# A change to a kernel

A Trainium2 kernel in Tile. Each change is traced through the code before it is run; then its result is given, and at the end why.

## The inputs

From the reference program:

~~~python
D_MODEL = 1024
BATCH = 1
SEQ = 1024
DEPTH = 1
NSA_HEADS = 8
NSA_KV_GROUPS = 2
NSA_HPG = NSA_HEADS // NSA_KV_GROUPS
NSA_HEAD_DIM = 64
NSA_WIDTH = NSA_HEADS * NSA_HEAD_DIM
KV_WIDTH = NSA_KV_GROUPS * NSA_HEAD_DIM
CMP_BLOCK = 32
CMP_STRIDE = 16
CMP_HIDDEN = 128
SEL_BLOCK = 64
SEL_TOPK = 16
WINDOW = 512
Q_BLOCK = 128
S5_GROUP = 16
S5_WIDTH = 512
S5_GROUPS = S5_WIDTH // S5_GROUP
S5_STATE = 64
DT_MIN = 1e-3
DT_MAX = 1e-1
D_FF = 2816
CONV_WIDTH = 3
COLS_Q = NSA_WIDTH
COLS_KV = 6 * KV_WIDTH
COLS_NSA_GATE = 3 * NSA_HEADS
COLS_S5 = S5_WIDTH
COLS_MERGE = 2 * D_MODEL
IN_COLS = COLS_Q + COLS_KV + COLS_NSA_GATE + COLS_S5 + COLS_MERGE
LN_EPS = 1e-5
NEG_INF = -1e30
SEL_FORCE = 1e9
kernel_name = 'hybrid_nsa_s5_convffn_deepnorm_adaln'
_first_inputs = setup_inputs
_narrow_inputs = setup_inputs
~~~

The reference program's inputs, by name, type and shape:

~~~text
x: float32 [1, 1024, 1024]
c: float32 [1, 1024]
w_ada: float32 [1, 1024, 6144]
b_ada: float32 [1, 6144]
w_in: float32 [1, 1024, 3864]
pe_ck: float32 [1, 32, 64]
w_ck1: float32 [1, 32, 64, 128]
w_ck2: float32 [1, 128, 64]
pe_cv: float32 [1, 32, 64]
w_cv1: float32 [1, 32, 64, 128]
w_cv2: float32 [1, 128, 64]
w_nsa_out: float32 [1, 512, 1024]
s5_a_re: float32 [1, 32, 64]
s5_a_im: float32 [1, 32, 64]
s5_b_re: float32 [1, 32, 64, 16]
s5_b_im: float32 [1, 32, 64, 16]
s5_c_re: float32 [1, 32, 16, 64]
s5_c_im: float32 [1, 32, 16, 64]
s5_d: float32 [1, 32, 16]
s5_log_dt: float32 [1, 32]
w_s5_glu: float32 [1, 512, 2048]
w_o: float32 [1, 1024, 1024]
ln1_g: float32 [1, 1024]
ln1_b: float32 [1, 1024]
w_up: float32 [1, 1024, 5632]
conv_w: float32 [1, 3, 5632]
conv_b: float32 [1, 5632]
w_down: float32 [1, 2816, 1024]
ln2_g: float32 [1, 1024]
ln2_b: float32 [1, 1024]
~~~

## The kernel

This version passes the check below. Parts that the changes do not touch are left out, as marked.

~~~python
import math
from contextlib import ExitStack
import concourse.bass as bass
import concourse.tile as tile
from concourse import mybir
from concourse._compat import with_exitstack
from concourse.masks import make_identity
F32 = mybir.dt.float32
F32R = mybir.dt.float32r
I32 = mybir.dt.int32
AF = mybir.ActivationFunctionType
OP = mybir.AluOpType
PSUM = bass.MemoryType.PSUM
P = 128
T = 1024
D = 1024
KD = D // P
NT = T // P
# ... lines 19 to 21 left out
DFF = 2816
NF = DFF // P
NEG = -1.0e30
EPS = 1.0e-5
ALPHA = 2.0 ** 0.25
# ... lines 27 to 33 left out
):
    nc = tc.nc
    V, A, G, TE, SP = nc.vector, nc.scalar, nc.gpsimd, nc.tensor, nc.sync
    cst = ctx.enter_context(tc.tile_pool(name="cst", bufs=1))
    sp = ctx.enter_context(tc.tile_pool(name="sp", bufs=1))
    pp = ctx.enter_context(tc.tile_pool(name="pp", bufs=1, space=PSUM))
    dp = ctx.enter_context(tc.tile_pool(name="dp", bufs=1, space=bass.MemoryType.DRAM))
    def ap(t, off, *dims):
        return bass.AP(tensor=t.tensor, offset=t.offset + off, ap=[list(d) for d in dims])
    def At(shape, dt=F32, name="a"):
        return sp.tile(shape, dt, name=name, tag="A", bufs=4)
    def Bt(shape, dt=F32, name="b"):
        return sp.tile(shape, dt, name=name, tag="B", bufs=20)
    def Ct(shape, dt=F32, name="c"):
        return sp.tile(shape, dt, name=name, tag="C", bufs=4)
    def mm(name="mm"):
        return pp.tile([P, 1024], F32, name=name, tag="mm", bufs=2)
    def ps(shape=(P, 512), name="ps"):
        return pp.tile(list(shape), F32, name=name, tag="ps", bufs=4)
    def st(shape, name, bufs=2, dt=F32):
        return sp.tile(shape, dt, name=name, tag=name, bufs=bufs)
    bc = lambda a, shape: a.to_broadcast(list(shape))
    class Stream:
# ... lines 57 to 59 left out
        def add(self, pieces, shape, eng=None, dest=None, raw_only=False, scale=None):
            self.specs.append((pieces, shape, eng, dest, raw_only, scale))
            return len(self.specs) - 1
        def load(self, upto):
            while self.nl < min(upto, len(self.specs)):
                pieces, shape, eng, dest, _, _ = self.specs[self.nl]
# ... lines 66 to 68 left out
                    r = sp.tile([P] + list(shape), F32, name="wr", tag="wr", bufs=3)
# ... lines 70 to 73 left out
        def split(self, upto):
            while self.ns < min(upto, len(self.specs)):
                i = self.ns
                _, shape, eng, dest, raw_only, scale = self.specs[i]
# ... lines 78 to 103 left out
    W = Stream()
    def colw(w, ncols, c0, n, k0=0, nk=8):
        return ap(w, k0 * P * ncols + c0, [ncols, P], [P * ncols, nk], [1, n])
    def mm3(po, wh, wl, rh, rl, start, stop, skip=False):
        TE.matmul(po, wh, rh, start=start, stop=False, skip_group_check=skip)
        TE.matmul(po, wh, rl, start=False, stop=False, skip_group_check=skip)
        TE.matmul(po, wl, rh, start=False, stop=stop, skip_group_check=skip)
    ident = cst.tile([P, P], F32, name="ident")
# ... lines 112 to 153 left out
        elif kind in "cC":
# ... lines 155 to 158 left out
        for _ in range(n_late(kind, n) if (kind, n) != ("n", 1) else 0):
# ... lines 160 to 198 left out
        V.tensor_scalar(v, var, EPS, None, op0=OP.add)
# ... lines 200 to 203 left out
        V.scalar_tensor_tensor(dst, t, 1.5, dst, op0=OP.add, op1=OP.mult)
# ... lines 205 to 215 left out
    mod = cst.tile([P, 4, 8], F32, name="mod")
# ... lines 217 to 237 left out
    for c0 in range(0, NT, 4):
# ... lines 239 to 314 left out
    bias_t = lambda: sp.tile([P, 2176], F32, name="bias", tag="bias", bufs=1)
# ... lines 316 to 330 left out
        for a, src in enumerate((s5_c_re, s5_c_im)):
# ... lines 332 to 376 left out
        V.tensor_scalar(nn, nn, MAGIC, None, op0=OP.subtract)
# ... lines 378 to 383 left out
        V.tensor_scalar(q, nn, 0.25, MAGIC, op0=OP.mult, op1=OP.add)
        V.tensor_scalar(q, q, MAGIC, None, op0=OP.subtract)
        V.scalar_tensor_tensor(q, q, -4.0, nn, op0=OP.mult, op1=OP.add)
        V.tensor_mul(z, q, q)
        V.tensor_scalar(nn, z, 2.5, None, op0=OP.is_gt)
        V.scalar_tensor_tensor(nn, z, 0.5, nn, op0=OP.is_lt, op1=OP.subtract)
        V.scalar_tensor_tensor(q, z, 1.0, q, op0=OP.is_equal, op1=OP.mult)
# ... lines 391 to 394 left out
        V.scalar_tensor_tensor(a1, a1, 1.0, ang, op0=OP.add, op1=OP.mult)
# ... lines 396 to 398 left out
        V.tensor_scalar(a2, a2, 1.0, None, op0=OP.add)
# ... lines 400 to 478 left out
    x1_d = dp.tile([T, D], F32, name="x1_d")
# ... lines 480 to 518 left out
    def s5_steps():
# ... lines 520 to 561 left out
        E = ret.pop()
        for q4 in range(4):
# ... lines 564 to 623 left out
            e0, e1 = E[:, 0], E[:, 1]
# ... lines 625 to 643 left out
            X = Bt([P, 2, 4, P], name="s5X")
# ... lines 645 to 650 left out
            Sc = E = e0 = e1 = None
            yield 2.9
            for g2 in range(2):
                pr = slice(64 * g2, 64 * g2 + 64)
                V.tensor_sub(X[0:64, g2, :, N2], r0[pr, 0, :, N1], r0[pr, 1, :, N1])
                V.tensor_add(X[64:128, g2, :, N2], r1[pr, 0, :, N1], r1[pr, 1, :, N1])
                yield 2.3
            r0 = r1 = None
            if q4 < 3:
                yield from S["make_E"](q4 + 1, ret)
                E = ret.pop()
            else:
                yield None
            Y = Bt([P, 8, 2, 4, 16], name="s5Y")
            for sh in range(2):
                py = ps(name="s5py")
                for s2 in range(2):
                    s = 2 * sh + s2
                    o = 256 * s2
                    for g2 in range(2):
                        c0 = slice(o + P * g2, o + P * g2 + P)
                        TE.matmul(py[:, c0], U[:, g2, s], Tt[:, g2, s], start=(s2 == 0 and g2 == 0), stop=False,
                                  skip_group_check=True)
                        TE.matmul(py[:, c0], X[:, g2, s], S["VB"][:, g2, s], start=False, stop=True, skip_group_check=True)
                pyr = py.rearrange("p (s g j h) -> p s g j h", s=2, g=2, j=8)
                for g2 in range(2):
                    for s2 in range(2):
                        A.activation(Y[:, :, g2, 2 * sh + s2], pyr[:, s2, g2], AF.Gelu_apprx_tanh)
            A.dma_start(ap(ys_d, q4 * 1024, [4096, P], [1, 1024]), Y.rearrange("p j g s h -> p (j g s h)"))
            U = Tt = X = Y = py = pyr = None
    S5_US, N_HAND = 6.0, 18
    block, debt = [0], [0.0]
    def s5_block(budget):
        debt[0] = max(debt[0] - budget, -budget)
        while debt[0] < 0:
            t = next(s5, 0)
            if t == 0:
                break
            if t is None:
# ... lines 690 to 694 left out
    def gemmT(p, wh, wl, rh, rl, K):
        for h in range(2):
            if h:
                s5_block(S5_US)
            c0 = slice(512 * h, 512 * h + 512)
            for k in range(K):
                mm3(p[:, c0], wh[:, k], wl[:, k], rh(k)[:, c0], rl(k)[:, c0], k == 0, k == K - 1)
    def late(v, k, hold={}):
# ... lines 703 to 705 left out
        if k < KD - 1:
            return
        acc = hold.pop(v)
# ... lines 709 to 713 left out
        SP.dma_start(br, ap(b_ada, v * D, [0, 1], [1, D]))
        for h in range(2):
            p = ps(name="grow")
            TE.matmul(p[0:1], ones[:, 0:1], acc[:, 512 * h:512 * h + 512], start=True, stop=True)
            V.tensor_add(br[:, 512 * h:512 * h + 512], br[:, 512 * h:512 * h + 512], p[0:1])
        SP.dma_start(gr_d[gi:gi + 1], br)
    sgs = {}
    def z_gate(m):
        wh, wl = W.get(zm_i[m])
# ... lines 723 to 727 left out
        gemmT(sgs[m], wh, wl, hH, hL, KD)
    late_n = [0]
    def late_steps(kind, n):
        for _ in range(n_late(kind, n)):
            late(*lateada[late_n[0]])
            late_n[0] += 1
    def z_out(m):
        sg = Bt([P, 1024], name="sg")
        A.activation(sg, sgs.pop(m), AF.Tanh, scale=0.5)
# ... lines 737 to 740 left out
    def raw_kv(a):
        pe = pe_ck if a == 0 else pe_cv
        per = Bt([32, 2, 64], name="per")
        SP.dma_start(per, ap(pe, 0, [64, 32], [0, 2], [1, 64]))
        wh, wl = W.get(kc_i[a])
        p = mm("kc")
        gemmT(p, wh, wl, hH, hL, KD)
        pt = ps(name="pet")
        TE.transpose(pt[:, 0:32], per.rearrange("p a d -> p (a d)"), ident[0:32, 0:32])
        peT = Bt([P, 32], name="peT")
        V.tensor_copy(peT, pt[:, 0:32])
        R = [Bt([P, 8, 2, 64], name="cR") for _ in range(2)]
        for g in range(2):
            raw = p[64 * g:64 * g + 64].rearrange("p (m r) -> p r m", r=16)
            for par in range(2):
                o = slice(64 * par, 64 * par + 64)
# ... lines 757 to 762 left out
        for ab in range(2):
            for q in range(2):
                t = Bt([P, 4, 2, P], F32R, name="cRs")
                src = R[ab][:, 4 * q:4 * q + 4].rearrange("p r g m -> p r (g m)")
                A.activation(t[:, :, 0], src, AF.Copy)
                V.tensor_sub(t[:, :, 1], src, t[:, :, 0].bitcast(F32))
                Rs[a].append(t)
    ph_ = {}
    def compress_mm(a, ab):
        if ab == 0:
            ph_[a] = ps((P, 256), name="ph")
        w1h, w1l = W.get(ck1_i[a, ab])
# ... lines 775 to 779 left out
    def compress(a):
        compress_mm(a, 1)
        ph = ph_.pop(a)
        w2 = w_ck2 if a == 0 else w_cv2
        w2r = Bt([P, 64], name="w2r")
        SP.dma_start(w2r, ap(w2, 0, [64, P], [1, 64]))
        Rs[a] = None
        hx, hy = Bt([P, 2, P], name="chx"), Bt([P, P], name="chy")
        A.activation(hx[:, 0], ph[:, 128:256], AF.Copy)
        V.tensor_add(hx[:, 0], ph[:, 0:128], hx[:, 0])
        A.activation(hx[:, 1], hx[:, 0], AF.Tanh, scale=0.5)
        V.scalar_tensor_tensor(hy, hx[:, 1], 1.0, hx[:, 0], op0=OP.add, op1=OP.mult)
        V.tensor_scalar(hy, hy, 0.5, None, op0=OP.mult)
        hh, hl = Bt([P, P], F32R, name="chh"), Bt([P, P], F32R, name="chl")
        A.activation(hh, hy, AF.Copy)
        V.tensor_sub(hl, hy, hh.bitcast(F32))
        w2h, w2l = Bt([P, 2, 64], F32R, name="w2h"), Bt([P, 2, 64], F32R, name="w2l")
        for d in range(2):
            A.activation(w2h[:, d], w2r, AF.Copy)
            V.tensor_sub(w2l[:, d], w2r, w2h[:, d].bitcast(F32))
        if a == 0:
            pk = ps((P, P), name="pkc")
            mm3(pk, w2h.rearrange("p a d -> p (a d)"), w2l.rearrange("p a d -> p (a d)"), hh, hl, True, True)
            pk3 = pk.rearrange("p (g n) -> p g n", g=2)
            for g in range(2):
                A.activation(KH[0, g][:, 0:64], pk3[:, g], AF.Copy)
                V.tensor_sub(KL[0, g][:, 0:64], pk3[:, g], KH[0, g][:, 0:64].bitcast(F32))
        else:
            pv = ps((P, P), name="pvc")
            for g in range(2):
                s = slice(64 * g, 64 * g + 64)
                mm3(pv[0:64, s], hh[:, s], hl[:, s], w2h[:, 0], w2l[:, 0], True, True, skip=True)
            pv3 = pv[0:64].rearrange("p (g d) -> p g d", g=2)
            A.activation(vcs[0:64, :, 0:64], pv3, AF.Copy)
            V.tensor_sub(vcs[0:64, :, 64:128], pv3, vcs[0:64, :, 0:64].bitcast(F32))
    Vs = []
    gate = cst.tile([P, NT, 24], F32, name="gate")
    any_c = cst.tile([P, 1], F32, name="any_c")
    G.memset(any_c, 1.0)
    G.affine_select(any_c, any_c, pattern=[[0, 1]], compare_op=OP.is_ge, fill=0.0, base=-31, channel_multiplier=1)
    def values(th):
        Vs.extend(Bt([P, 2, 2, 2, P], F32R, name="Vs") for _ in range(2))
        pn = [ps((P, 280), name="pn") for _ in range(4)]
        for kk, (k0, nk) in enumerate(((0, 3), (3, 3), (6, 2))):
            wh, wl = W.get(nat_i[th, kk])
            for k2 in range(nk):
                k = k0 + k2
                for i4 in range(4):
                    c0 = slice(P * (4 * th + i4), P * (4 * th + i4) + P)
                    TE.matmul(pn[i4], hH(k)[:, c0], wh[:, k2], start=(k == 0), stop=False)
                    TE.matmul(pn[i4], hH(k)[:, c0], wl[:, k2], start=False, stop=False)
                    TE.matmul(pn[i4], hL(k)[:, c0], wh[:, k2], start=False, stop=(k == 7))
        for i4 in range(4):
            i = 4 * th + i4
            v = Vs[i // 2][:, i % 2]
            src = pn[i4][:, 0:256].rearrange("p (s g d) -> p s g d", s=2, g=2)
            A.activation(v[:, :, :, 0:64], src, AF.Copy)
            V.tensor_sub(v[:, :, :, 64:128], src, v[:, :, :, 0:64].bitcast(F32))
            A.activation(gate[:, i], pn[i4][:, 256:280], AF.Tanh, scale=0.5)
        gs = gate[:, 4 * th:4 * th + 4]
        V.tensor_scalar(gs, gs, 0.5, 0.5, op0=OP.mult, op1=OP.add)
        if th == 0:
            V.tensor_scalar(gate[:, 0, 0:24:3], gate[:, 0, 0:24:3], any_c, None, op0=OP.mult)
    KH, KL = {}, {}
    Q = {}
    def keys(b):
        wh, wl = W.get(kq_i["k", b])
        p = mm("kT")
        gemmT(p, wh, wl, hH, hL, KD)
        for g in range(2):
            if b == 0:
                KH[b, g], KL[b, g] = Ct([P, 1088], F32R, name="kh"), Ct([P, 1088], F32R, name="kl")
                kh, kl = KH[b, g][:, 64:], KL[b, g][:, 64:]
            else:
                kh, kl = KH[b, g], KL[b, g] = Bt([P, 1024], F32R, name="kh"), Bt([P, 1024], F32R, name="kl")
            src = p[64 * g:64 * g + 64]
            own, oth = slice(64 * g, 64 * g + 64), slice(64 - 64 * g, 128 - 64 * g)
            A.activation(kh[own], src, AF.Copy)
            A.activation(kh[oth], src, AF.Copy)
            V.tensor_sub(kl[own], src, kh[own].bitcast(F32))
            V.tensor_sub(kl[oth], src, kh[own].bitcast(F32))
    def queries(m):
        wh, wl = W.get(kq_i["q", m])
        p = mm("qT")
        gemmT(p, wh, wl, hH, hL, KD)
        for hh in range(2):
            q = Bt([P, 1024], F32R, name="q")
            own, oth = slice(64 * hh, 64 * hh + 64), slice(64 - 64 * hh, 128 - 64 * hh)
            sc = 0.125 * 2.0 ** (2 * m + hh)
            A.activation(q[own], p[own], AF.Copy, scale=sc)
# ... lines 870 to 872 left out
    with tc.manual_schedule(engines={V.engine, A.engine, G.engine, TE.engine}):
# ... lines 874 to 881 left out
    assert next(s5, 0) == 0
# ... lines 883 to 887 left out
    W.over_raw = False
# ... lines 889 to 894 left out
    G.tensor_scalar(bias0, bias0, 0.5, 1.0, op0=OP.mult, op1=OP.mult)
    sel_ = lambda a, pat, base, cm: G.affine_select(a, a, pattern=pat, compare_op=OP.is_ge, fill=NEG, base=base,
# ... lines 897 to 905 left out
    def stage1(hp, i, res):
# ... lines 907 to 912 left out
        joint = i < NT - 1
        if (hp, i) in EARLY:
            ts = [Bt([P, 1024], name="Pm") for _ in range(i + 1)]
# ... lines 916 to 921 left out
        ng = st([P, 2, 3], "ng", 3)
        dn = st([P, 2, 3], "dn", 3)
        fc = st([P, 2, 3], "fc", 3)
# ... lines 925 to 927 left out
        for ii in range(2):
# ... lines 929 to 931 left out
            def cmp_min(pc):
                V.tensor_tensor_reduce(Pm[ii][:, CC:CC + 64], pc, bt[:, BCM + 64 * i:BCM + 64 * i + 64], scale=sl,
                                       scalar=3.0e38, op0=OP.add, op1=OP.min, accum_out=ng[:, ii, 0:1])
            p = mm("Ss")
            b0, o = (0, 64) if joint else (64, 0)
            for c0 in range(0, ns + o, 512):
                c1 = min(ns + o, c0 + 512)
                TE.matmul(p[:, c0:c1], lq, KC0[:, b0 + c0:b0 + c1], start=True, stop=False)
                TE.matmul(p[:, c0:c1], lq, KC1[:, b0 + c0:b0 + c1], start=False, stop=True)
            V.tensor_tensor_reduce(Pm[ii][:, 0:ns], p[:, o:o + ns], bt[:, 1024 - ns:1024], scale=sl, scalar=3.0e38,
                                   op0=OP.add, op1=OP.min, accum_out=ng[:, ii, 1:2])
            if joint:
                cmp_min(p[:, 0:64])
            yield
            p = mm("Sw")
            for c0 in range(0, nw, 512):
                c1 = min(nw, c0 + 512)
                TE.matmul(p[:, c0:c1], lq, KH[1, g][:, k0 + c0:k0 + c1], start=True, stop=False, skip_group_check=True)
                TE.matmul(p[:, c0:c1], lq, KL[1, g][:, k0 + c0:k0 + c1], start=False, stop=True, skip_group_check=True)
# ... lines 951 to 953 left out
            V.tensor_tensor_reduce(Pm[ii][:, CW:CW + nw], p[:, 0:nw], bt[:, BW + 640 - nw:BW + 640], scale=sl,
                                   scalar=3.0e38, op0=OP.add, op1=OP.min, accum_out=ng[:, ii, 2:3])
# ... lines 956 to 958 left out
            for br, c0, n in rng:
                A.activation(Pm[ii][:, c0:c0 + n], Pm[ii][:, c0:c0 + n], AF.Exp, bias=ng[:, ii, br:br + 1], scale=-1.0,
                             accum_out=dn[:, ii, br:br + 1])
            V.reciprocal(fc[:, ii], dn[:, ii])
# ... lines 963 to 965 left out
            yield
# ... lines 967 to 969 left out
    def stage2(hp, i, res):
# ... lines 971 to 975 left out
        items.append((CC, vcs[:, g]))
        if i % 2 == 0:
            accs[hp] = ps(name="oacc")
        acc = accs[hp]
        a0 = 256 * (i % 2)
        def flush(gr, ptile, first, last):
            nmm = 2 * len(gr)
            n = 0
            for hl in range(2):
                for w, (_, vt) in enumerate(gr):
                    n += 1
                    TE.matmul(acc[:, a0:a0 + 256], vt, ptile[:, hl, 256 * w:256 * w + 256],
                              start=(first and n == 1), stop=(last and n == nmm), skip_group_check=True)
        pend = []
        for gi in range(0, len(items), 2):
            gr = items[gi:gi + 2]
            p = ps(name="pT")
            wt = 256 * len(gr)
            for w, (c0, _) in enumerate(gr):
                for e in range(2):
                    o = 256 * w + P * e
                    TE.transpose(p[:, o:o + P], Pm[e][:, c0:c0 + P], ident)
            pt = Ptr[:, pt_n[0] % 4]
            pt_n[0] += 1
            A.activation(pt[:, 0, 0:wt], p[:, 0:wt], AF.Copy)
            V.tensor_sub(pt[:, 1, 0:wt], p[:, 0:wt], pt[:, 0, 0:wt].bitcast(F32))
            if len(pend) == 2:
                flush(*pend.pop(0), False)
            pend.append((gr, pt, gi == 0))
            yield
        while pend:
            flush(*pend.pop(0), len(pend) == 0)
        if i % 2 == 1:
# ... lines 1009 to 1012 left out
            tmp = sp.tile([64, 512], F32, name="otmp", tag="misc", bufs=2)
            A.activation(tmp, acc[64:128], AF.Copy)
# ... lines 1015 to 1018 left out
        if i == IORD[hp][-1]:
# ... lines 1020 to 1023 left out
            oT.pop((hp, "y"))
            Q[2 * hp] = Q[2 * hp + 1] = None
    def merge(a, na, b, nb):
        da = db = 0
        while da < na or db < nb:
            if db >= nb or (da < na and da * nb <= db * na):
                next(a, None)
                da += 1
            else:
                next(b, None)
                db += 1
        for _ in a:
            pass
        for _ in b:
            pass
    yr, yT = {}, []
    def load_y(kt):
        yr[kt] = Bt([P, 8, P], name="yr")
        for b in range(2):
            SP.dma_start(yr[kt][:, :, 64 * b:64 * b + 64],
                         ap(ys_d, (2 * (kt % 2) + b) * 1024 + (kt // 2) * 64, [4096, P], [128, 8], [1, 64]))
    def make_yT(kt):
        yh, yl = (Ct if kt < 2 else Bt)([P, 1024], F32R, name="yh"), Bt([P, 1024], F32R, name="yl")
        for jh in range(2):
            p = ps(name="pyT")
            for j4 in range(4):
                j = 4 * jh + j4
                TE.transpose(p[:, P * j4:P * j4 + P], yr[kt][:, j], ident)
            src = p.rearrange("p (j c) -> p j c", j=4)
            dst = lambda t: t.rearrange("p (c j) -> p j c", j=8)[:, 4 * jh:4 * jh + 4]
            A.activation(dst(yh), src, AF.Copy)
            V.tensor_sub(dst(yl), src, dst(yh).bitcast(F32))
        yr.pop(kt)
        yT.append((yh, yl))
    units = [(hp, i) for hp in range(NH // 2) for i in IORD[hp]]
    res = [dict() for _ in units]
    for n in range(AHEAD):
        for _ in stage1(*units[n], res[n]):
# ... lines 1062 to 1066 left out
    for n, u in enumerate(units):
# ... lines 1068 to 1071 left out
        else:
            for _ in s2:
                pass
        res[n].clear()
# ... lines 1076 to 1080 left out
    KH = KL = Q = Vs = Ptr = None
    def brow(dst, src, off):
        SP.dma_start(dst, ap(src, off, [0, P], [1, D]))
    b1, g1b = bias_t(), Bt([P, 1024], name="g1b")
    l1g, l1b = b1[:, 0:1024], b1[:, 1024:2048]
    brow(g1b, gr_d, 0)
    V.tensor_scalar(g1b, g1b, 0.5, None, op0=OP.mult)
    brow(l1g, ln1_g, 0)
    brow(l1b, ln1_b, 0)
    W.scales[0] = g1b
    mixF = [At([P, 8, 512], name="mixF") for _ in range(2)]
    sgs = {}
    def load_sg(d):
        if d < KD:
            ga, gb = Bt([P, 1024], name="ga"), Bt([P, 1024], name="gb")
            SP.dma_start(ga, zm_d[d])
            SP.dma_start(gb, zm_d[8 + d])
            sgs[d] = (ga, gb)
    def split_mix(i, khs=(0, 1)):
        for kh in khs:
            ms = Bt([P, 2, 4, P], F32R, "ms")
            src = mixF[i // 4][:, 4 * kh:4 * kh + 4, P * (i % 4):P * (i % 4) + P]
            A.activation(ms[:, 0], src, AF.Copy)
            G.tensor_sub(ms[:, 1], src, ms[:, 0].bitcast(F32))
            mss.setdefault(i, []).append(ms)
    mss = {}
    load_sg(0)
    wo = []
    for d in range(KD):
        ga, gb = sgs.pop(d)
        wa = W.get(p3_i[d][0])
# ... lines 1112 to 1115 left out
        wb = W.get(p3_i[d][1])
        load_sg(d + 1)
        V.scalar_tensor_tensor(ga, ga, 1.0, pa, op0=OP.add, op1=OP.mult)
        s2 = Ct([P, 1024], name="s2")
        for h in range(2):
            c0 = slice(512 * h, 512 * h + 512)
            pg = ps(name="zg2")
            for k in range(4):
                mm3(pg, wb[0][:, k], wb[1][:, k], yT[k][0][:, c0], yT[k][1][:, c0], k == 0, k == 3)
            A.activation(s2[:, c0], pg, AF.Tanh, scale=0.5)
            V.scalar_tensor_tensor(s2[:, c0], s2[:, c0], 1.0, pz[:, c0], op0=OP.add, op1=OP.mult)
            V.scalar_tensor_tensor(s2[:, c0], gb[:, c0], 1.0, s2[:, c0], op0=OP.add, op1=OP.mult)
            V.scalar_tensor_tensor(mixF[h][:, d], s2[:, c0], 0.5, ga[:, c0], op0=OP.mult, op1=OP.add)
        if 2 <= d < 6:
            wo.append(W.get(wo_i[d - 2]))
        if d == 5:
            split_mix(0, (0,))
    oT = yT = None
    wo += [W.get(i) for i in wo_i[4:]]
    h2s, ops, y0 = {}, {}, []
    OPA = (3, 5, 6, 7)
    def operand(j):
        if j in OPA:
            t = At([P, 2, 4, 512], F32R, "h2a")
# ... lines 1140 to 1146 stand in the diff
            if t is not None:
                pass
# ... lines 1149 to 1196 stand in the diff
            set_operand(j, q, a, b, op, V, V, c0, c1, a if j != 2 else None)
    def ln_scale(src):
        m = st([P, 2], "lnm")
        rs = st([P, 1], "lnr")
        nm = st([P, 1], "lnn")
        stats(m, src)
        rsqrt(rs, m[:, 1:2], 1)
        V.scalar_tensor_tensor(nm, m[:, 0:1], -1.0, rs, op0=OP.mult, op1=OP.mult)
        return m, rs, nm
    def ln_affine(dst, src, gm, bt):
        mv_ = st([P, 2], "lnm")
        rs = st([P, 1], "lnr")
        stats(mv_, src)
        V.scalar_tensor_tensor(dst, src, mv_[:, 0:1], gm, op0=OP.subtract, op1=OP.mult)
        rsqrt(rs, mv_[:, 1:2], 1)
        V.scalar_tensor_tensor(dst, dst, rs, bt, op0=OP.mult, op1=OP.add)
    def normalize(dst, src, split=False):
        m, rs, nm = ln_scale(src)
        if split:
# ... lines 1216 to 1221 stand in the diff
        if tag == "B":
            return Bt([P, 2, 4, P], F32R, name=name)
        return sp.tile([P, 2, 4, P], F32R, name=name, tag=tag, bufs=2)
    lo, hi = slice(0, 512), slice(512, 1024)
    f32 = lambda t: t.bitcast(F32)
    class Pair:
        def __init__(self, f):
            self.f, self.w, self.bank, self.taken, self.t, self.cv = f, {}, {}, set(), None, {}
            self.e = V if f < 2 else G
            self.c1 = W.get(up_i[f][0], ahead=1 if f < 2 else 3, split=1)
        def low(self):
            self.c0 = W.get(up_i[self.f][1], ahead=1 if self.f < 1 else 3, split=1)
        def plain(self, es):
            w = self.w
            if 1 in es:
                self.t12 = wtile("wh", "uh"), wtile("wl", "ul")
            h, l = self.t12
            for e in es:
                src = self.c1[:, 4:8] if e else self.c0[:, 0:4]
                A.activation(h[:, e], src, AF.Copy)
# ... lines 1242 to 1263 stand in the diff
            self.less_hi(es)
            self.less_lo(es)
        def cross_add(self):
            self.us1 = sp.tile([P, 4, P], F32, name="us1", tag="misc", bufs=2)
            V.tensor_add(self.us1, self.c0[:, 0:4], self.c1[:, 4:8])
        def cross_hl(self):
            t, us1 = wtile("C", "u1"), self.us1
            A.activation(t[:, 0], us1, AF.Copy)
            self.e.tensor_sub(t[:, 1], us1, f32(t[:, 0]))
# ... lines 1273 to 1280 stand in the diff
            A.activation(h, t, AF.Copy)
            self.e.tensor_sub(l, t, f32(h))
            self.w[6], self.w[7] = (h[:, 0], l[:, 0]), (h[:, 1], l[:, 1])
            self.us2 = None
# ... lines 1285 to 1293 stand in the diff
            if bk in "YZ" and "Y" not in self.bank:
                p = mm("up")
                self.bank["Y"], self.bank["Z"] = p[:, 0:512], p[:, 512:]
            elif bk not in self.bank:
                self.bank[bk] = ps(name="up" + bk)
            po = self.bank[bk][:, c]
            wh, wl = self.w[j] if part == 0 else self.w.pop(j)
            for q in range(4):
                h, l = (t[:, c] for t in ops[j][q])
                TE.matmul(po, wh[:, q], h, start=(q == 0 and j not in (3, 4, 7)), stop=False, skip_group_check=True)
                TE.matmul(po, wh[:, q], l, start=False, stop=False, skip_group_check=True)
                TE.matmul(po, wl[:, q], h, start=False, stop=(q == 3), skip_group_check=True)
            if take and self.f < 2 and j in (1, 2, 5):
                self.take(j, c)
        def take(self, j, c=slice(0, 512)):
            t, r = self.parts()
            po = self.bank["Z" if j == 2 else "Y" if j == 5 else "X"][:, c]
            if j == 1:
                V.tensor_sub(r, po, t)
            elif 7 - j in self.taken:
                V.tensor_add(t[:, c], po, t[:, c])
            else:
                A.activation(t[:, c], po, AF.Copy)
            self.taken.add(j)
        def tap0(self, e, half, src):
            if e not in self.cv:
                self.cv[e] = Bt([P, 1024], name="cv")
            m = self.f + NF * e
            A.activation(self.cv[e][:, half], src, AF.Identity, bias=cw[:, 3, m:m + 1], scale=cw[:, 2, m:m + 1])
        def taps(self, e, half, src):
            m, dst, c = self.f + NF * e, self.cv[e], half.start
            for d in (1, 2):
                V.scalar_tensor_tensor(dst[:, c + d:c + 512], src[:, 0:512 - d], cw[:, 2 - d, m:m + 1],
                                       dst[:, c + d:c + 512], op0=OP.mult, op1=OP.add)
        def seam(self, e, src):
            m, dst = self.f + NF * e, self.cv[e]
            for d in (1, 2):
                V.scalar_tensor_tensor(dst[:, 512:512 + d], src[:, 512 - d:512], cw[:, 2 - d, m:m + 1],
                                       dst[:, 512:512 + d], op0=OP.mult, op1=OP.add)
        def value_hi(self):
            t, _ = self.parts()
            Z = self.bank["Z"]
            self.tap0(0, hi, Z)
            V.tensor_sub(t, Z, t)
            self.taps(0, hi, Z)
        def value_lo(self):
            t, _ = self.parts()
            X = self.bank["X"]
            V.tensor_add(X, X, t)
            self.tap0(0, lo, X)
            self.taps(0, lo, X)
            self.seam(0, X)
        def gate_sum(self):
            _, r = self.parts()
            V.tensor_add(r, self.bank["V"], r)
        def gate(self):
            _, r = self.parts()
            Y, g = self.bank["Y"], self.bank["V"]
            V.tensor_add(g, Y, r)
            self.tap0(1, lo, Y)
            self.tap0(1, hi, g)
            self.taps(1, lo, Y)
            self.taps(1, hi, g)
            self.seam(1, Y)
        def out(self):
            cv = self.cv
            A.activation(cv[1], cv[1], AF.Silu)
            G.tensor_mul(cv[0], cv[0], cv[1])
            SP.dma_start(ff_d[self.f], cv[0])
    cw = cst.tile([P, 4, 2 * NF], F32, name="cw")
    for a in range(2):
        crow = sp.tile([88, P], F32, name="crow", tag="misc", bufs=2)
        if a == 0:
            SP.dma_start(crow, ap(conv_w, 0, [P, 88], [1, P]))
        else:
            SP.dma_start(crow[0:44], ap(conv_w, 4 * DFF, [P, 44], [1, P]))
            SP.dma_start(crow[44:88], ap(conv_b, 0, [P, 44], [1, P]))
        p = ps(name="cwp")
        TE.transpose(p[:, 0:88], crow, ident[0:88, 0:88])
# ... lines 1373 to 1415 stand in the diff
        while len(ff_l) < min(n, NF):
            t = Bt([P, 1024], F32R, name="fl")
            SP.dma_start(t.bitcast(F32), ff_d[len(ff_l)])
            ff_l.append(t)
    ff_l = []
    def prep_down(f):
        load_ff(f + 1)
        fh, fl = Bt([P, 1024], F32R, name="fh"), ff_l[f]
        ff_l[f] = None
        A.activation(fh, fl.bitcast(F32), AF.Copy)
        V.tensor_sub(fl, fl.bitcast(F32), fh.bitcast(F32))
        ffs[f] = (fh, fl), W.get(dn_i[f], ahead=2, split=1)
        load_ff(f + 1 + 0)
    def down(p, fs, i, n):
        s = slice(512 * n, 512 * n + 512)
        c0 = slice(P * i, P * i + P)
        for e, f in enumerate(fs):
# ... lines 1433 to 1436 left out
    def out_rows(i):
        f = facc[i]
        if i == NT - 1:
            mv_ = st([P, 2], "lnm")
            rs = st([P, 1], "lnr")
            stats(mv_, f)
            V.scalar_tensor_tensor(f, f, mv_[:, 0:1], l2g, op0=OP.subtract, op1=OP.mult)
            rsqrt(rs, mv_[:, 1:2], 1)
            CUT = (512,)
            for q, (a, b) in enumerate(zip((0,) + CUT, CUT + (1024,))):
                V.scalar_tensor_tensor(f[:, a:b], f[:, a:b], rs, l2b[:, a:b], op0=OP.mult, op1=OP.add)
                (A if q % 2 else SP).dma_start(ap(out, i * P * D + a, [D, P], [1, b - a]), f[:, a:b])
            return
        m, rs, nm = ln_scale(f)
        A.activation(f, f, AF.Identity, bias=nm, scale=rs)
        V.tensor_mul(f[:, 0:512], f[:, 0:512], l2g[:, 0:512])
# ... lines 1453 to 1485 stand in the diff
    pairs[1].sums_add()
    pairs[1].sums_hl()
    def step(f):
        pr, last = pairs[f], pairs.pop(f - 1)
        nx = None
        if f < NF - 1:
            nx = pairs[f + 1] = Pair(f + 1)
            nx.low()
        pr.product(2)
        last.gate()
        last.out()
        pr.product(5)
        pr.take(2)
        if nx:
            nx.cross_add()
            nx.less_sub((0, 1))
            nx.cross_hl()
            nx.less_hi((0, 1))
        pr.take(5)
        if nx:
            nx.plain((1, 0))
            nx.sums_add()
        pr.product(1)
        pr.take(1)
        if nx:
            nx.less_lo((0, 1))
        pr.product(4)
        pr.value_hi()
        pr.product(7)
        pr.value_lo()
        pr.product(6)
        pr.gate_sum()
        if nx:
            nx.sums_hl()
        pr.product(3)
    def step1():
        pr, last = pairs[1], pairs.pop(0)
        nx = pairs[2] = Pair(2)
        nx.low()
        pr.product(1, take=False)
        last.value_hi()
        last.value_lo()
        pr.take(1)
        nx.plain((0, 1))
        pr.product(6)
        last.gate_sum()
        last.gate()
        last.out()
        pr.product(7)
        nx.cross_add()
        nx.less_sub((0, 1))
        nx.cross_hl()
        nx.less_hi((0, 1))
        pr.value_hi()
        nx.sums_add()
        nx.less_lo((0, 1))
# ... lines 1542 to 1551 stand in the diff
    brow(g2b, gr_d, D)
    W.scales[1] = g2b
    load_ff(len(DG[0]))
    for f_ in DG[0]:
        prep_down(f_)
    facc = [Ct([P, 1024], name="facc") if i % 4 < 2 else
            sp.tile([P, 1024], F32, name="facc", tag=("wh", "wl")[i % 2], bufs=2) for i in range(NT)]
    for i in range(NT):
        SP.dma_start(facc[i], ap(x1_d, i * P * D, [D, P], [1, D]))
    pr.gate()
    pr.out()
    snaps = None
    b1 = bias_t()
    l2g, l2b = b1[:, 0:1024], b1[:, 1024:2048]
    brow(l2g, ln2_g, 0)
    brow(l2b, ln2_b, 0)
    for g, fs in enumerate(DG):
        nxt = list(DG[g + 1]) if g + 1 < len(DG) else []
        for i in range(NT):
            if nxt:
                prep_down(nxt.pop(0))
            for n in range(2):
                p = ps(name="dn")
                down(p, fs, i, n)
                s = slice(512 * n, 512 * n + 512)
                V.scalar_tensor_tensor(facc[i][:, s], facc[i][:, s], ALPHA if g == 0 else 1.0, p, op0=OP.mult, op1=OP.add)
            if g == len(DG) - 1:
                out_rows(i)
        for f in fs:
            ffs.pop(f)
# ... lines 1582 to 1585 left out
def kernel(**inputs):
# ... lines 1587 to 1593 left out
    for name in _INS:
        a = _np.ascontiguousarray(inputs[name])
        arrays[f"in_{name}_dram"] = a
        args.append(nc.dram_tensor(f"in_{name}_dram", a.shape, _mybir.dt.from_np(a.dtype), kind="ExternalInput").ap())
    for i, (shape, dtype) in enumerate(_OUTS):
        dt = _mybir.dt.from_np(_np.dtype(dtype))
        args.append(nc.dram_tensor(f"out_{i}_dram", shape, dt, kind="ExternalOutput").ap())
# ... lines 1601 to 1605 left out
~~~

## The check

Each version is built for the chip and then run in the instruction-level simulator with its race detector on. The run must end, and the outputs must be finite and agree with the reference within bounds. A version can fail by a data race, a semaphore race, a deadlock, NaN or inf, wrong values, a read of memory that it has not written, or a refusal by the build. The simulator fills memory that was never written with NaN and refuses most reads of bytes that still belong to an earlier tile. Tile gives a tile its slot at its first write; tiles of one tag take their slots in the order in which the code first writes them, while other ready work may be reordered; a deadlock over slots is found when the kernel is built.

## Change 1, to the kernel above

~~~diff
--- before.py
+++ after.py
@@ -1140,7 +1140,6 @@
             ops[j] = [(t[:, 0, q], t[:, 1, q]) for q in range(4)]
         else:
             ops[j] = [(t[:, 0], t[:, 1]) for t in [Bt([P, 2, 512], F32R, "h2b") for _ in range(4)]]
-    sum_n = [0]
     def set_operand(j, q, a, b=None, op=None, e0=None, e1=None, c0=0, c1=512, t=None):
         hi, lo = (t[:, c0:c1] for t in ops[j][q])
         if b is not None:
@@ -1149,48 +1148,43 @@
             elif c1 - c0 == 512:
                 t = sp.tile([P, 512], F32, name="h2s", tag="misc", bufs=2)
             else:
-                sum_n[0] += 1
-                o = 1024 + 256 * (sum_n[0] % 4)
-                t = snaps[:, o:o + 256]
+                t = sp.tile([P, 256], F32, name="h2s", tag="misc", bufs=2)
             e0.tensor_tensor(t, a, b, op=op)
             a = t
         A.activation(hi, a, AF.Copy)
         e1.tensor_sub(lo, a, hi.bitcast(F32))
-    def h2_rows(i0, ni, ys):
+    def h2_rows(i0, ni, ys, q):
         n = P * ni
-        for q in range(4):
-            p = ps(name="h2p")
-            if ni == 4:
-                p1 = ps(name="h2p")
-            for e in range(2):
-                k = q + 4 * e
-                pe = (p, p1)[e] if ni == 4 else p[:, n * e:n * e + n]
-                for i4 in range(ni):
-                    TE.transpose(pe[:, P * i4:P * i4 + P], h2s[i0 + i4][:, P * k:P * k + P], ident)
-                A.activation(ys[q][e], pe, AF.Identity, bias=mod[:, 3, k:k + 1], scale=mod[:, 2, k:k + 1])
-        for i4 in range(ni):
-            h2s.pop(i0 + i4)
-    def h2_first():
-        y0.extend((t[:, 0], t[:, 1]) for t in [Bt([P, 2, 512], name="h2y") for _ in range(4)])
-        h2_rows(0, 4, y0)
-        operand(5)
-        for q in range(4):
-            e0, e1 = (G, G)
-            set_operand(5, q, y0[q][0], y0[q][1], OP.add, e0, e1)
-    def h2_second():
-        operand(3)
-        for q in range(4):
-            set_operand(3, q, y0[q][0], e1=G)
-    y1 = []
-    def h2_next(part):
-        if part == 0:
+        p = ps(name="h2p")
+        if ni == 4:
+            p1 = ps(name="h2p")
+        for e in range(2):
+            k = q + 4 * e
+            pe = (p, p1)[e] if ni == 4 else p[:, n * e:n * e + n]
+            for i4 in range(ni):
+                TE.transpose(pe[:, P * i4:P * i4 + P], h2s[i0 + i4][:, P * k:P * k + P], ident)
+            A.activation(ys[q][e], pe, AF.Identity, bias=mod[:, 3, k:k + 1], scale=mod[:, 2, k:k + 1])
+    y1, part0 = [], []
+    def h2_first(q):
+        if q == 0:
+            y0.extend((t[:, 0], t[:, 1]) for t in [Bt([P, 2, 512], name="h2y") for _ in range(4)])
+        h2_rows(0, 4, y0, q)
+    def h2_next(part, q):
+        if part == 0 and q == 0:
             y1.extend((t[:, 0], t[:, 1]) for t in [Bt([P, 2, 512], name="h2y") for _ in range(4)])
         c = slice(256 * part, 256 * part + 256)
-        h2_rows(4 + 2 * part, 2, [(a[:, c], b[:, c]) for a, b in y1])
-    def h2_sums(j, c0=0, c1=512):
+        h2_rows(4 + 2 * part, 2, [(a[:, c], b[:, c]) for a, b in y1], q)
+    def h2_op(j, q):
         if j not in ops:
             operand(j)
-        for q in range(4):
+        if j == 5:
+            set_operand(5, q, y0[q][0], y0[q][1], OP.add, V, V)
+        else:
+            set_operand(3, q, y0[q][0], e1=V)
+    def h2_sums(j, c0=0, c1=512, qs=range(4)):
+        if j not in ops:
+            operand(j)
+        for q in qs:
             (a11, a12), (a21, a22) = (t[:, c0:c1] for t in y0[q]), (t[:, c0:c1] for t in y1[q])
             a, b, op = {2: (a21, a22, OP.add), 1: (a11, a22, OP.add), 4: (a22, None, None),
                         6: (a21, a11, OP.subtract), 7: (a12, a22, OP.subtract)}[j]
@@ -1216,6 +1210,34 @@
             V.tensor_scalar(dst[:, 0:512], src[:, 0:512], rs, nm, op0=OP.mult, op1=OP.add)
         c0 = 512 if split else 0
         A.activation(dst[:, c0:], src[:, c0:], AF.Identity, bias=nm, scale=rs)
+    def row_norms(hr, xi, p, i, split):
+        s, m = st([P, 4], "lns"), st([P, 4], "lnm4")
+        v, t, rs = st([P, 2], "lnv"), st([P, 2], "lnt"), st([P, 2], "lnr2")
+        def inv_std(k):
+            c = slice(k, k + 1)
+            V.tensor_scalar(v[:, c], s[:, 2 * k + 1:2 * k + 2], 1.0 / D, EPS, op0=OP.mult, op1=OP.add)
+            A.activation(t[:, c], v[:, c], AF.Sqrt)
+            V.reciprocal(rs[:, c], t[:, c])
+            V.tensor_mul(t[:, c], rs[:, c], rs[:, c])
+            V.scalar_tensor_tensor(t[:, c], t[:, c], -0.5, v[:, c], op0=OP.mult, op1=OP.mult)
+            V.scalar_tensor_tensor(rs[:, c], t[:, c], 1.5, rs[:, c], op0=OP.add, op1=OP.mult)
+        V.scalar_tensor_tensor(hr, xi, ALPHA, p, op0=OP.mult, op1=OP.add, accum_out=s[:, 0:1])
+        V.tensor_scalar(m[:, 0:1], s[:, 0:1], -1.0 / D, None, op0=OP.mult)
+        A.activation(p, hr, AF.Square, bias=m[:, 0:1], accum_out=s[:, 1:2])
+        V.scalar_tensor_tensor(xi, hr, m[:, 0:1], l1g, op0=OP.add, op1=OP.mult)
+        yield
+        inv_std(0)
+        V.scalar_tensor_tensor(xi, xi, rs[:, 0:1], l1b, op0=OP.mult, op1=OP.add, accum_out=s[:, 2:3])
+        V.tensor_scalar(m[:, 1:2], s[:, 2:3], -1.0 / D, None, op0=OP.mult)
+        SP.dma_start(ap(x1_d, i * P * D, [D, P], [1, D]), xi)
+        A.activation(hr, xi, AF.Square, bias=m[:, 1:2], accum_out=s[:, 3:4])
+        yield
+        inv_std(1)
+        V.tensor_mul(m[:, 2:3], m[:, 1:2], rs[:, 1:2])
+        if split:
+            V.tensor_scalar(hr[:, 0:512], xi[:, 0:512], rs[:, 1:2], m[:, 2:3], op0=OP.mult, op1=OP.add)
+        c0 = 512 if split else 0
+        A.activation(hr[:, c0:], xi[:, c0:], AF.Identity, bias=m[:, 2:3], scale=rs[:, 1:2])
     def wtile(tag, name):
         if tag == "C":
             return Ct([P, 2, 4, P], F32R, name=name)
@@ -1242,22 +1264,26 @@
                 self.e.tensor_sub(l[:, e], src, f32(h[:, e]))
                 w[5 if e else 2] = h[:, e], l[:, e]
         def less_sub(self, es):
+            if self.f < 2:
+                t = sp.tile([P, 4, P], F32, name="ush", tag="misc", bufs=2)
+                self.us = {e: t for e in es}
+            elif 0 in es:
+                self.us = Bt([P, 2, 4, P], name="us")
             if 0 in es:
-                self.us = Bt([P, 2, 4, P], name="us")
                 self.t34 = wtile("C", "uh"), wtile("B", "ul")
             for e in es:
                 src = self.c0 if e else self.c1
-                V.tensor_sub(self.us[:, e], src[:, 4 * e:4 * e + 4], src[:, 4 - 4 * e:8 - 4 * e])
+                V.tensor_sub(self.us[e] if self.f < 2 else self.us[:, e], src[:, 4 * e:4 * e + 4], src[:, 4 - 4 * e:8 - 4 * e])
         def less_hi(self, es):
             v = slice(None) if len(es) == 2 else es[0]
-            A.activation(self.t34[0][:, v], self.us[:, v], AF.Copy)
+            A.activation(self.t34[0][:, v], self.us[v] if self.f < 2 else self.us[:, v], AF.Copy)
         def less_lo(self, es):
             h, l = self.t34
             v = slice(None) if len(es) == 2 else es[0]
-            V.tensor_sub(l[:, v], self.us[:, v], f32(h[:, v]))
+            V.tensor_sub(l[:, v], self.us[v] if self.f < 2 else self.us[:, v], f32(h[:, v]))
             for e in es:
                 self.w[3 + e] = h[:, e], l[:, e]
-            if 1 in es:
+            if self.f < 2 or 1 in es:
                 self.us = None
         def less(self, es):
             self.less_sub(es)
@@ -1273,8 +1299,12 @@
             self.w[1] = t[:, 0], t[:, 1]
             self.us1 = None
         def sums_add(self):
-            self.us2 = Bt([P, 2, 4, P], name="us")
-            V.tensor_add(self.us2.rearrange("p a k c -> p (a k) c"), self.c0, self.c1)
+            if self.f < 2:
+                V.tensor_add(self.c0, self.c0, self.c1)
+                self.us2 = self.c0.rearrange("p (a k) c -> p a k c", a=2)
+            else:
+                self.us2 = Bt([P, 2, 4, P], name="us")
+                V.tensor_add(self.us2.rearrange("p a k c -> p (a k) c"), self.c0, self.c1)
             self.c0 = self.c1 = None
         def sums_hl(self):
             h, l, t = wtile("wh", "uh"), wtile("wl", "ul"), self.us2
@@ -1285,9 +1315,8 @@
         def parts(self):
             o = 1024 * (self.f % 2)
             if self.t is None:
-                self.t = (sp.tile([P, 512], F32, name="upt", tag="misc", bufs=2) if self.f == 1 else
-                          snaps[:, o:o + 512])
-            return self.t, snaps[:, o + 512:o + 1024]
+                self.t = part0[0][:, o // 2:o // 2 + 512] if self.f < 2 else snaps[:, o:o + 512]
+            return self.t, None if snaps is None else snaps[:, o + 512:o + 1024]
         def product(self, j, part=None, take=True):
             c = slice(0, 512) if part is None else slice(256 * part, 256 * part + 256)
             bk = "Z" if j in (2, 4) else "Y" if j in (3, 5) else "X" if j in (1, 7) else "V"
@@ -1373,43 +1402,78 @@
         V.tensor_copy(cw[:, 2 * a:2 * a + 2], p[:, 0:88].rearrange("p (a b) -> p a b", a=2))
     split_mix(0, (1,))
     pairs = {}
-    for i in range(NT):
-        half, i4 = i // 4, i % 4
+    def row(i, fill, late):
         xi = Bt([P, 1024], name="xi")
         SP.dma_start(xi, ap(x, i * P * D, [D, P], [1, D]))
         p = mm("wo")
-        c0 = slice(P * i4, P * i4 + P)
-        for kh, ms in enumerate(mss.pop(i)):
-            for k4 in range(4):
-                k = 4 * kh + k4
-                for n in range(2):
-                    s = slice(512 * n, 512 * n + 512)
-                    TE.matmul(p[:, s], ms[:, 0, k4], wo[k][0][:, s], start=(k == 0), stop=False)
-                    TE.matmul(p[:, s], ms[:, 0, k4], wo[k][1][:, s], start=False, stop=False)
-                    TE.matmul(p[:, s], ms[:, 1, k4], wo[k][0][:, s], start=False, stop=(k == KD - 1))
-        if i + 1 < NT:
-            split_mix(i + 1)
-        hr = (Ct if i < 6 else Bt)([P, 1024], name="hr")
-        V.scalar_tensor_tensor(hr, xi, ALPHA, p, op0=OP.mult, op1=OP.add)
-        ln_affine(xi, hr, l1g, l1b)
-        SP.dma_start(ap(x1_d, i * P * D, [D, P], [1, D]), xi)
-        normalize(hr, xi, i == NT - 1)
+        msl = mss.pop(i)
+        for k in range(KD):
+            ms, k4 = msl[k // 4], k % 4
+            for n in range(2):
+                s = slice(512 * n, 512 * n + 512)
+                TE.matmul(p[:, s], ms[:, 0, k4], wo[k][0][:, s], start=(k == 0), stop=False)
+                TE.matmul(p[:, s], ms[:, 0, k4], wo[k][1][:, s], start=False, stop=False)
+                TE.matmul(p[:, s], ms[:, 1, k4], wo[k][0][:, s], start=False, stop=(k == KD - 1))
+            if k % 2:
+                for g in fill[k // 2]:
+                    g()
+        ms = None
+        msl.clear()
+        if i == NT - 1:
+            wo.clear()
+        hr = (Ct if i < 4 or i in (5, 6) else Bt)([P, 1024], name="hr")
         h2s[i] = hr
-        if i == 4:
-            h2_first()
-        if i == 6:
-            h2_second()
-            h2_next(0)
-            for f in range(2):
-                pairs[f] = Pair(f)
-                pairs[f].plain((1,))
-                pairs[f].less((0,))
-                if f == 0:
-                    pairs[f].low()
-                    pairs[f].plain((0,))
-                    pairs[f].less((1,))
+        steps = row_norms(hr, xi, p, i, i == NT - 1)
+        for l in late:
+            next(steps, None)
+            for g in l:
+                g()
+    g1b = W.scales[0] = snaps = None
+    none = [[]] * 4
+    for i in range(4):
+        row(i, none, [[lambda: split_mix(i + 1)], [], []])
+    hand = tc.manual_schedule(engines={V.engine, A.engine, G.engine, TE.engine})
+    hand.__enter__()
+    mixs = lambda i: [[lambda: split_mix(i + 1, (0,))], [lambda: split_mix(i + 1, (1,))]] if i + 1 < NT else [[], []]
+    do = lambda f, *a: lambda: f(*a)
+    def drop(i0, i1):
+        for i in range(i0, i1):
+            h2s.pop(i)
+    def first_weights(f, step):
+        if step == 0:
+            pairs[f] = Pair(f)
+        elif step == 1:
+            pairs[f].plain((1,))
+        elif step == 2:
+            pairs[f].low()
+            pairs[f].plain((0,))
+        elif step == 3:
+            pairs[f].less((1,))
+        elif step == 5:
+            pairs[f].product(5, take=False)
+        elif step == 6:
+            pairs[f].take(5)
+        elif step == 7:
+            pairs[f].less((0,))
+        elif step == 4:
+            pairs[f].cross_add()
+            pairs[f].cross_hl()
+            pairs[f].sums_add()
+    row(4, mixs(4) + [[], []], [[], [], []])
+    m_ = mixs(5)
+    row(5, [m_[0] + [do(h2_first, 0)], m_[1] + [do(h2_first, 1)], [do(h2_first, 2)], [do(h2_first, 3), do(drop, 0, 4)]],
+        [[do(h2_op, 5, 0), do(h2_op, 5, 1)], [do(h2_op, 5, 2)], [do(h2_op, 5, 3)]])
+    row(6, mixs(6) + [[], []],
+        [[do(h2_op, 3, 0), do(h2_op, 3, 1)], [do(h2_op, 3, 2)], [do(h2_op, 3, 3), do(first_weights, 0, 0),
+                                                          do(first_weights, 0, 1)]])
+    part0.append(Bt([P, 1024], name="upt0"))
+    row(7, [[do(first_weights, 0, 7)], [do(first_weights, 0, 2), do(first_weights, 1, 0)],
+            [do(h2_next, 0, 0), do(h2_next, 0, 1), do(first_weights, 0, 3)],
+            [do(h2_next, 0, 2), do(h2_next, 0, 3), do(drop, 4, 6), do(first_weights, 0, 4),
+             do(first_weights, 1, 1)]],
+        [[do(first_weights, 0, 5), do(first_weights, 1, 5), do(first_weights, 1, 7)],
+         [do(first_weights, 0, 6), do(first_weights, 1, 6), do(h2_sums, 2, 0, 256, (0, 1))], [do(h2_sums, 2, 0, 256, (2, 3))]])
     mixF = wo = None
-    g1b = W.scales[0] = None
     snaps = bias_t()
     ffs = {}
     def load_ff(n):
@@ -1453,33 +1517,32 @@
         G.tensor_mul(f[:, 512:], f[:, 512:], l2g[:, 512:])
         G.tensor_add(f, f, l2b)
         SP.dma_start(ap(out, i * P * D, [D, P], [1, D]), f)
+    h2_sums(4, 0, 256)
     for f in range(2):
-        for j in (5, 3):
-            pairs[f].product(j)
-    for j in (2, 4):
-        h2_sums(j, 0, 256)
+        pairs[f].product(3)
     for j in (2, 4):
         pairs[0].product(j, 0)
-    h2_next(1)
-    for j in (2, 4):
-        h2_sums(j, 256, 512)
+    for q in range(4):
+        h2_next(1, q)
+    drop(6, 8)
+    for q in range(4):
+        h2_sums(2, 256, 512, (q,))
+        h2_sums(4, 256, 512, (q,))
     for j in (2, 4):
         pairs[0].product(j, 1)
-    pairs[0].cross_add()
-    pairs[0].cross_hl()
-    pairs[0].sums_add()
+    pairs[1].low()
+    pairs[1].plain((0,))
+    pairs[1].product(2)
     pairs[0].sums_hl()
     h2_sums(6)
-    pairs[1].low()
-    pairs[1].plain((0,))
+    pairs[0].product(6)
     pairs[1].less((1,))
-    pairs[1].product(2)
-    pairs[0].product(6)
+    pairs[1].product(4)
     h2_sums(1)
-    pairs[1].product(4)
     pairs[0].product(1)
     h2_sums(7)
     pairs[0].product(7)
+    part0.clear()
     y0 = y1 = None
     pairs[1].cross_add()
     pairs[1].cross_hl()
@@ -1542,10 +1605,10 @@
         pr.value_lo()
         pr.gate_sum()
         nx.sums_hl()
-    with tc.manual_schedule(engines={V.engine, A.engine, G.engine, TE.engine}):
-        step1()
-        for f in range(2, NF):
-            step(f)
+    step1()
+    for f in range(2, NF):
+        step(f)
+    hand.__exit__(None, None, None)
     pr = pairs.pop(NF - 1)
     ops.clear()
     g2b = Bt([P, 1024], name="g2b")
~~~

### Trace

1. The diff, hunk by hunk.
 - `sum_n` goes. 256-wide sums move from `snaps` to tag `misc`.
 - `h2_rows`, `h2_first`, `h2_next` and `h2_sums` work per q. `h2_op` is new, and `part0` is added.
 - `row_norms` is a generator with `accum_out` sums. It writes Square results into PSUM `p`.
 - `less_*` for f < 2 uses a `misc` tile held in a dict. `sums_add` for f < 2 runs in place in `c0` (tag `wr`).
 - `parts` for f < 2 takes `t` from `part0[0]`.
 - The row loop becomes `row(i, fill, late)`. Rows 4 to 7 run under a manual schedule, and `hr` is in C for 0..3, 5, 6 and in B for 4, 7. `part0.append(Bt([P, 1024], name="upt0"))` is new.
 - The products and sums after the rows are reordered. `hand.__exit__` now comes after all steps.

2. Do closures and list lengths hold? `lambda: split_mix(i + 1)` runs inside `row` for the same i. `mixs` binds its own i. `fill` has 4 entries, indexed by k // 2 at k = 1, 3, 5, 7. `late` has 3 entries and the generator has two yields, so the third `next` finishes it. Row 7 gets `mixs`-free lists, and row 6 has already made `mss[7]`. Closed.

3. Are the row norm operands written before they are read? `s[:, 0:1]` comes from the first `accum_out`, `m[:, 0:1]` from it, `s[:, 1:2]` from Square, then `inv_std(0)`. The second round uses `s[:, 2:3]`, `m[:, 1:2]`, `s[:, 3:4]`, `inv_std(1)` and `m[:, 2:3]`. Square writes fp32 into `p`, and the Trainium skill's page on PSUM allows ScalarE 4-byte writes there. `p` is last read by the first `V.scalar_tensor_tensor`, ahead of Square. The variance is the sum over D plus EPS, and the Newton step matches `rsqrt`'s form. Closed.

4. Can `snaps` be None when used? `take(5)` calls `parts`, which returns `part0[0][:, 0:512]` or `[:, 512:1024]` and None for `r`. Only `t` is used for j = 5. `h2_sums(2, 0, 256, ...)` now takes a `misc` tile. `part0.clear()` comes after both `self.t` are cached. Closed.

5. Pair data order. Pair 0: `less((0,))` needs c1, `low` fetches c0, then `plain((0,))`, `less((1,))`, `cross_add`, and last the in-place `sums_add`. All readers of the old c0 precede the overwrite. Tag `wr` (3): c0 of pair 0, c1 and c0 of pair 1 after c1 of pair 0 dies at `sums_add`. That is 3 of 3, and `pairs[0].sums_hl()` then frees one. Closed.

6. PSUM. `product(5)` opens bank Y for both pairs in tag `mm` (2). Slot one was row 6's. Slot two was row 7's `p`, free after Square, which is issued earlier. `take(5)` reads Y before `product(3)` adds with start False. For Z, `product(2, 0)` and `product(4, 0)` finish before `product(2, 1)` clears the bank's bits. Closed.

7. Tag C (4) in row 7: `hr` 5 and 6, pair 0's `uh`, pair 0's `u1` make 4. `drop(4, 6)` follows the transposes of rows 4 and 5, so `hr` 5's slot goes to pair 1's `uh`. Pair 1's `u1` comes after `h2_next(1)` has used `hr` 6. Tag A: `mixF[0]` is dead after `split_mix(3)`, and `mixF[1]` after `split_mix(7)`, before `operand(3)` is written. Where `wo` lives is left out.

8. Tag B has 20 slots. Within the manual schedule each engine it lists keeps code order, so a slot must be freed by something written earlier. After row 7, at `h2_sums(4, 0, 256)`:
 - `h2y` of y0: 4; of y1: 4.
 - `upt0`: 1.
 - `h2b` of operand 2: 4; of operand 4: 4.
 - `ul` of pairs 0 and 1: 2.
 - `hr` 7: 1.
 The total is 20, exactly full. `xi` 7 had its last read in the third norm stage. This moment fits.

9. Next B request: `h2_sums(1)`, whose `operand(1)` makes four more `h2b`, since 1 is not in `OPA = (3, 5, 6, 7)`. What is free by then?
 - `hr` 7: freed by `h2_next(1, q)`.
 - Pair 0's `ul`: w[3] and w[4] are consumed by `product(3)` and by `product(4, 0)` and `(4, 1)`.
 - Pair 1's `ul`: consumed by its `product(3)` and `product(4)`, both before `h2_sums(1)`.
 - Operands 2 and 4: read by every later pair through `ops[j]`, so held.
 Held: 4 + 4 + 1 + 4 + 4 = 17.

10. By hand through `h2_sums(1)`. q = 0 first writes `ops[1][0]`: 18. q = 1: 19. q = 2: 20. q = 3 wants a 21st slot. Could a y tile have died? Case 7 is `(a12, a22, OP.subtract)`. a12 is half of `y0[q]`, and a22 half of `y1[q]`, for every q, and `h2_sums(7)` is written after `h2_sums(1)`. All eight y tiles stay live.

11. Could `upt0` have died? Pair 0's half is read by `value_hi` (`V.tensor_sub(t, Z, t)`) and `value_lo` (`V.tensor_add(X, X, t)`) in `step1`, much later, on V. Pair 1's half is read later still. `part0.clear()` drops a list entry and does not remove those accesses. So the slot is held.

12. Was this tight before? In the passing code pair 0's `t` was in `snaps` and pair 1's in `misc`, so the same point held 16 + 4 = 20 B tiles, and this stretch lay outside the manual schedule. The new `upt0` makes 21, and `Bt` still says `bufs=20`.

13. The cycle. ACT's `A.activation(hi, a, AF.Copy)` into `ops[1][3]` waits for a B slot. The nearest releases are the y tiles, whose last readers are V sums of `h2_sums(7)`. For q = 0 that tile's release needs a V instruction which sits on V behind `e1.tensor_sub(lo, ...)` for `ops[1][3]`, and that needs the blocked ACT copy. `upt0` waits for `step1`, behind `pairs[0].product(1)`, which reads `ops[1][3]`. Nothing written earlier frees a slot.

14. Forecast. Data order, PSUM banks and formulas hold where the lines are printed. The B count of 21 against 20 does not depend on timing or on the unprinted placement of `wo`, which is finished by then. The slot allocation should be found stuck when the kernel is built, before any value is computed.

Verdict before the run: it deadlocks (chance of passing: 12 in 100).

### Result

The version deadlocked.

~~~text
DeadlockException: Deadlock detected!
Tile wr_8880 (needed by I-8881, InstDMACopy from kernel.py::71) is waiting for a slot of tag 'wr' (without tag= or offset=, a tile's tag is its name) of pool 'sp' (bufs=3); all of that tag's slots are held by wr_8582, wr_8876, wr_8878.
Tile h2b_8946 (needed by I-8957, InstActivation from kernel.py::1154) is waiting for a slot of tag 'B' of pool 'sp' (bufs=20); all of that tag's slots are held by h2b_8708, h2b_8709, h2b_8710, h2b_8711, h2b_8738, h2b_8739, h2b_8740, h2b_8741, h2b_8943, h2b_8944, h2b_8945, h2y_8312, h2y_8313, h2y_8314, h2y_8315, h2y_8596, h2y_8597, h2y_8598, h2y_8599, upt0_8546.
If the tiles on a line above must be live at the same time, raise bufs= for their tag or give some of them another tag.
  line 1664, in kernel: with _tile.TileContext(nc, schedule_with_timeline_sim=True) as tc:
~~~

## Trying a fix

Steps 9 to 13 found it: `h2b_8946` is `ops[1][3]`, stuck behind twenty B holders including `upt0_8546`; `wr_8880` is likely only a waiting prefetch. A y slot can be made to die earlier. Making `h2_sums(7)` precede `h2_sums(1)` does that without another buffer and leaves the product order in bank X alone.

~~~diff
--- before.py
+++ after.py
@@ -1190,4 +1190,6 @@
                         6: (a21, a11, OP.subtract), 7: (a12, a22, OP.subtract)}[j]
             set_operand(j, q, a, b, op, V, V, c0, c1, a if j != 2 else None)
+            if j == 1:
+                y0[q] = y1[q] = None
     def ln_scale(src):
         m = st([P, 2], "lnm")
@@ -1539,7 +1541,7 @@
     pairs[1].less((1,))
     pairs[1].product(4)
+    h2_sums(7)
     h2_sums(1)
     pairs[0].product(1)
-    h2_sums(7)
     pairs[0].product(7)
     part0.clear()
~~~

With sums 7 done, each q of `h2_sums(1)` ends the use of `y0[q]` and `y1[q]`, so `ops[1][3]` finds a slot. Sum 7 overwrites only a12 and sum 1 only a11, so values hold. Operand 7 takes the fourth A slot. The remaining risk is a later slot wait or a wrong value in the new norm code, which the build deadlock hid. Chance of passing: 72 in 100.

The patched version passed the check.

The patched version passed, so the shortage of B slots was the fault, and the wait on `wr` was indeed no second one; it was not run on a chip. The patch cures the fault and keeps the change whole. In code order the sums of `h2_sums(7)` now stand ahead of those of `h2_sums(1)` and of `pairs[0].product(1)`. No run tested `y0[q] = y1[q] = None` without the swap, or the swap without it. Tag B still stands exactly full at `h2_sums(4, 0, 256)`.

## Why change 1 failed

The message shows twenty holders of tag B, which is its `bufs=20`, and a twenty-first tile waiting. A slot must be freed by work that does not itself wait for the blocked write, whether through data or through the order of its engine. That each engine it lists keeps code order under the manual schedule is the reading of the trace; no printed line states it. Before the change `upt0` was not in tag B, and this stretch lay outside the manual schedule, so ready work such as `pairs[1].product(4)` could likely run early and free a slot.

On a chip. The build stops while the instructions are being ordered, so no program exists and nothing reaches a chip.

The trace in hindsight. The forecast was right, and steps 9, 10, 11 and 13 decided it. Step 12 is false in "the same point held 16 + 4 = 20 B tiles". In the earlier passing code `pairs[1].product(4)` stood after `h2_sums(1)`, so pair 1's `ul` was also live in code order, giving 21. That product did not need operand 1, so outside the manual schedule it could likely run first. Step 8 is too strict in "a slot must be freed by something written earlier": work written later on another engine can also free one, if it does not wait for the blocked write. Step 13 follows the waits themselves, so the forecast does not rest on that sentence. Step 5 closed `wr` at "3 of 3" although parts of the load code are left out. The trace did not foresee a fourth `wr` waiting, but the patched version passed with tag `wr` untouched, so that wait was a consequence.

To carry over. When a change adds a long-lived tile to a full tag or brings code under a manual schedule, count that tag at each later first write. Then check that the last reader behind each needed release does not wait for that write, through data or through the order of its engine. A last reader written ahead of the write is the plain case; one written later on another engine has to be traced.
